# A change to a kernel

A Trainium2 kernel in Tile for eight cores. Each change is traced through the code before it is run; then its result is given, and at the end why.

## The inputs

From the reference program:

~~~python
D_MODEL = 1024
BATCH = 1
SEQ = 512
DEPTH = 2
N_MIXERS = 2
N_A = (DEPTH + 1) // 2
N_B = DEPTH // 2
HG_EXPAND = 128
HG_HEADS = D_MODEL // 128
HG_FDIM = HG_HEADS * HG_EXPAND
HG_VDIM = D_MODEL // HG_HEADS
HG_CHUNK = 64
FOX_HEAD_DIM = 64
FOX_HEADS = D_MODEL // FOX_HEAD_DIM
FOX_BLOCK = 128
D_FF = 4 * D_MODEL
N_MOD = 6
EPS = 1e-6
kernel_name = "hybrid_hgrn2_fox_adaln_block"
_drawn_inputs = setup_float32
def setup_float32(seed: int = 0) -> dict:
    key = jax.random.key(0)
    ks = jax.random.split(key, 20)
    D, F = D_MODEL, HG_FDIM
    nrm = jax.random.normal
    return {
        "x": nrm(ks[0], (BATCH, SEQ, D), jnp.float32),
        "c": nrm(ks[1], (BATCH, D), jnp.float32),
        "w_mod": nrm(ks[2], (DEPTH, D, N_MOD * D), jnp.float32) * (0.5 * D ** -0.5),
        "b_mod": nrm(ks[3], (DEPTH, N_MOD * D), jnp.float32) * 0.02,
        "norm1_w": 1.0 + 0.05 * nrm(ks[4], (DEPTH, D), jnp.float32),
        "norm2_w": 1.0 + 0.05 * nrm(ks[5], (DEPTH, D), jnp.float32),
        "hg_w_in": nrm(ks[6], (N_A, D, 2 * F + 2 * D), jnp.float32) * D ** -0.5,
        "hg_w_out": nrm(ks[7], (N_A, D, D), jnp.float32) * D ** -0.5,
        "hg_lb": 0.5 * nrm(ks[8], (DEPTH + 1, F), jnp.float32),
        "hg_gn_w": 1.0 + 0.05 * nrm(ks[9], (N_A, HG_VDIM), jnp.float32),
        "fox_w_in": nrm(ks[10], (N_B, D, 4 * D + FOX_HEADS), jnp.float32) * D ** -0.5,
        "fox_b_f": jax.random.uniform(ks[11], (N_B, FOX_HEADS), jnp.float32, 1.0, 4.0),
        "fox_qn_w": 1.0 + 0.05 * nrm(ks[12], (N_B, FOX_HEAD_DIM), jnp.float32),
        "fox_kn_w": 1.0 + 0.05 * nrm(ks[13], (N_B, FOX_HEAD_DIM), jnp.float32),
        "fox_w_out": nrm(ks[14], (N_B, D, D), jnp.float32) * D ** -0.5,
        "mlp_w1": nrm(ks[15], (DEPTH, D, D_FF), jnp.float32) * D ** -0.5,
        "mlp_w2": nrm(ks[16], (DEPTH, D_FF, D), jnp.float32) * D_FF ** -0.5,
        "final_w": 1.0 + 0.05 * nrm(ks[17], (D,), jnp.float32),
    }
def setup_float32(seed=0):
    import zlib
    import numpy as np
    out = dict(_drawn_inputs(seed))
    spreads = {}
    factors = {'norm1_w': 3.949,
     'hg_lb': 8.0,
     'hg_gn_w': 4.854,
     'fox_qn_w': 21.494,
     'fox_kn_w': 8.0,
     'norm2_w': 4.5}
    for name, (base, spread) in spreads.items():
        noise = np.random.default_rng([zlib.crc32(name.encode()), seed]).standard_normal(out[name].shape)
        drawn = base * np.exp(spread * noise) if base else spread * noise
        out[name] = __import__('jax').numpy.asarray(drawn.astype(out[name].dtype))
    for name, factor in factors.items():
        out[name] = (out[name] * factor).astype(out[name].dtype)
    return out
def setup_inputs():
    return {k: jnp.asarray(v).astype(jnp.bfloat16) for k, v in setup_float32(0).items()}
~~~

## The kernel

This version passes the check below. Parts that the changes do not touch are left out, as marked.

~~~python
import numpy as np
import concourse.bass as bass
from concourse import mybir
AF = mybir.ActivationFunctionType
ALU = mybir.AluOpType
AX = mybir.AxisListType
BF = mybir.dt.bfloat16
F32 = mybir.dt.float32
G = [list(range(8))]
R8 = ("core_a", "core_b", "hbm")
EPS = 1e-6
D, S = 1024, 512
NH = 2
N = S // NH
NB = N // 128
def input_shard_spec():
    return {
        "x": (None, None, R8),
        "c": (None, R8),
        "w_mod": (None, R8, None),
        "hg_w_out": (None, None, R8),
        "hg_lb": (None, R8),
        "fox_b_f": (None, R8),
        "fox_w_out": (None, None, R8),
        "mlp_w1": (None, None, R8),
        "mlp_w2": (None, R8, None),
    }
# ... lines 28 to 45 left out
def kernel(tc, ins, outs):
    nc = tc.nc
    from contextlib import ExitStack
    es = ExitStack()
    with es:
        cp = es.enter_context(tc.tile_pool(name="cp", bufs=1))
        wk = es.enter_context(tc.tile_pool(name="wk", bufs=2))
        pp = es.enter_context(tc.tile_pool(name="pp", bufs=1, space=bass.MemoryType.PSUM))
        ET = mybir.EngineType
        with tc.manual_schedule(engines={ET.PE, ET.Activation, ET.DVE, ET.Pool, ET.SP}):
            _body(tc, nc, ins, outs, cp, wk, pp)
def _body(tc, nc, ins, outs, cp, wk, pp):
    import ml_dtypes
    C = _consts()
    V, SC, PE, PL = nc.vector, nc.scalar, nc.tensor, nc.gpsimd
    ctr = [0]
    def nm(p):
        ctr[0] += 1
        return f"{p}_{ctr[0]}"
    def sb(shape, dt=F32, name="t"):
        return cp.tile(shape, dt, name=nm(name))
    def wt(shape, dt=F32, tag="t", bufs=2):
        return wk.tile(shape, dt, name=nm(tag), tag=tag, bufs=bufs)
    def ps(tag="mm", bufs=4, shape=(128, 512), dt=F32):
        return pp.tile(list(shape), dt, name=nm(tag), tag=tag, bufs=bufs)
    def psb():
        return ps("mm", 2)
    def psf():
        return ps("fl", 1)
    def psa():
        return ps("at", 2)
    def pss():
        return ps("sm", 1)
    def pso():
        return ps("o", 2)
    def warm(n, alloc=psf):
        p = alloc()
        for _ in range(n):
            PE.matmul(p[:], lhsT=onesb[:, 0:128], rhs=onesb[:], start=True, stop=True)
# ... lines 85 to 89 left out
    def ld(out, in_):
        nc.sync.dma_start(out=out, in_=in_)
    def gate(ap):
        V.memset(ap, 0.0)
# ... lines 94 to 107 left out
    def load_hw(i):
        sec = (1, 0, 3, 2)[i]
        ld(hw[:, :, i * 128:(i + 1) * 128], hwd[:, :, bass.ds(pid_sp * 128 + sec * 1024, 128)])
# ... lines 111 to 126 left out
    AT = sb([128, 4, 128], BF, "AT")
    PL.memset(AT[:], 0.0)
    hbrow, mbrow0, mbrow1, fbrow = (sb([128, n], BF, "brow") for n in (512, 512, 512, 514))
    PL.memset(hbrow[:], 0.0)
    splts = [sb([128, NB, 128], BF, "spl") for _ in range(NH)]
    th = sb([128, 1], F32, "cth")
    SC.activation(th[:], c_col[:], AF.Tanh, scale=0.5)
    ch = sb([128, 1], F32, "ch")
    V.tensor_scalar(ch[:], th[:], 0.5, 0.5, op0=ALU.mult, op1=ALU.add)
    cact = sb([128, 1], BF, "cact")
    V.tensor_mul(cact[:], ch[:], c_col[:])
# ... lines 138 to 149 left out
    def open_exchanges(which, tiles, views=()):
        if "cm" in coll:
            coll["cm"].__exit__(None, None, None)
        if which is None:
            return
        coll["dst"] = {k: t[:] for k, t in tiles.items()}
        n = len(tiles)
        if views:
            for k, f in views.items():
                coll["dst"][k] = f(tiles)
        coll["cm"] = tc.collective(replica_groups=G, shared_outs=[t[:] for t in tiles.values()], sems=len(coll["dst"]), stream="x")
        coll["cc"] = coll["cm"].__enter__()
        coll["sem"] = dict(zip(coll["dst"], coll["cc"].sems))
    def send(key, src, a2a=False):
        cc, dst, sem = coll["cc"], coll["dst"][key], coll["sem"][key]
        if a2a:
            inc = cc.remote_dma_broadcast_einops(dst, src, remote_sem=sem, rearrange="R p S f -> S p R f")
        else:
            inc = cc.remote_dma_broadcast_einops(dst, src, remote_sem=sem, repeat="R p f -> S p R f")
        cc.wait_inc(sem, inc, acquire=[dst])
        return dst
    def big(tag):
        return wt([128, 8, N], BF, tag, 4)
    def small():
        return wt([128, 8, NB], F32, "sse", 12)
# ... lines 175 to 184 left out
    xsse = send("xss", xss[:])
    mod = [sb([128, 48], F32, "mod") for _ in range(2)]
    pmod_tile = [None]
    def mod_mm(l, a, b, p=None):
        o_ = a
        if p is None:
            p = pss()
            pmod_tile[0] = p
        else:
            o_ = 0
        for m in range(a, b):
            PE.matmul(p[:, m - o_:m - o_ + 1], lhsT=wmod[l][:, m * 128:(m + 1) * 128], rhs=cact[:], start=True, stop=True)
        return p[:, 0:b - o_]
    def mod_out(p):
        mine = sb([128, p.shape[1]], F32, "mmine")
        V.tensor_copy(mine[:], p)
        return mine[:]
    def mod_recv(l, a, b, every):
        msum = sb([128, b - a], F32, "msum")
        V.tensor_reduce(msum[:], every.rearrange("p r f -> p f r"), axis=AX.X, op=ALU.add)
        V.tensor_add(mod[l][:, a:b], msum[:], bmod[l][:, a:b])
    mev = send("mod0a", mod_out(mod_mm(0, 0, 16)))
    for t in (mbrow0, mbrow1, fbrow):
        PL.memset(t[:], 0.0)
# ... lines 209 to 225 left out
    ld(ho[:], ins["hg_w_out"][0].rearrange("(k p) c -> p k c", p=128))
    w1 = [sb([128, 8, 512], BF, "w1")]
    w2 = [sb([128, 4, 1024], BF, "w2") for _ in range(2)]
    ld(w1[0][:], ins["mlp_w1"][0].rearrange("(k p) c -> p k c", p=128))
    ld(w2[0][:], ins["mlp_w2"][0].rearrange("(k p) c -> p k c", p=128))
    ld(wmod[1][:], ins["w_mod"][1])
# ... lines 232 to 238 left out
    PE.matmul(p[:, 0:128], lhsT=rows[:], rhs=identb, start=True, stop=True)
    cols = sb([128, 128], F32, "cols")
    V.tensor_copy(cols[:], p[:, 0:128])
    bmod = [cols[:, 0:48], cols[:, 48:96]]
    n1w = [cols[:, 96:104], cols[:, 104:112]]
    n2w = [cols[:, 112:120], cols[:, 120:128]]
    p = pss()
    PE.matmul(p[:, 0:3], lhsT=lrow[:], rhs=identb[0:3, 0:3], start=True, stop=True)
# ... lines 247 to 257 left out
    oml = sb([128, 1], F32, "oml")
    V.tensor_scalar(oml[:], lb[:], -1.0, 1.0, op0=ALU.mult, op1=ALU.add)
    fb = sb([128, 1], F32, "fb")
    V.tensor_scalar(fb[:], oml[:], 0.5, None, op0=ALU.mult)
# ... lines 262 to 266 left out
    V.tensor_scalar(kb[:], oml[:], -0.25, None, op0=ALU.mult)
    warm(7, pso)
    def own(dst, src, k):
        tmp = sb([128, k, 8], F32, "owntmp")
        V.tensor_mul(tmp[:], src.rearrange("p (m k) -> p m k", k=8), oneh[:].unsqueeze(1).to_broadcast([128, k, 8]))
        V.tensor_reduce(dst, tmp[:], axis=AX.X, op=ALU.add)
    def split_cols(rc, nb):
        hl = wt([128, 2, nb], BF, f"hl{nb}")
        V.tensor_copy(hl[:, 0, :], rc)
        V.tensor_sub(hl[:, 1, :], rc, hl[:, 0, :])
        return hl
    def bcast_cols(p2, hl, nb):
        for b in range(nb):
            for i in range(2):
                PE.matmul(p2[:, b * 128:(b + 1) * 128], lhsT=hl[:, i, b:b + 1].to_broadcast([128, 128]), rhs=identb, start=(i == 0), stop=(i == 1))
    def stats_0(sse, nb=NB):
        ss = wt([128, nb], F32, f"ss{nb}")
        V.tensor_reduce(ss[:], sse.rearrange("p r b -> p b r"), axis=AX.X, op=ALU.add)
        var = wt([128, nb], F32, f"var{nb}")
        V.tensor_scalar(var[:], ss[:], 1.0 / D, EPS, op0=ALU.mult, op1=ALU.add)
        r = wt([128, nb], F32, f"rs{nb}")
        PL.tensor_tensor(r[:], var[:], pwr[:, 0:nb], op=ALU.pow)
        return var, r, nb
    def stats_1(a):
        var, r, nb = a
        sd = wt([128, nb], BF, f"sd{nb}")
        V.tensor_mul(sd[:], var[:], r[:])
        return r, sd, split_cols(r[:], nb)
    def stats_a(sse, nb=NB):
        return stats_1(stats_0(sse, nb))
    def stats_act(sse, nb=NB, split=True):
        ss = wt([128, nb], F32, f"ss{nb}")
        V.tensor_reduce(ss[:], sse.rearrange("p r b -> p b r"), axis=AX.X, op=ALU.add)
        lv = wt([128, nb], F32, f"var{nb}")
        SC.activation(lv[:], ss[:], AF.Ln, bias=epscol[:], scale=1.0 / D)
        r = wt([128, nb], F32, f"rs{nb}")
        SC.activation(r[:], lv[:], AF.Exp, scale=-0.5)
        sd = wt([128, nb], BF, f"sd{nb}")
        SC.activation(sd[:], lv[:], AF.Exp, scale=0.5)
        return r, sd, split_cols(r[:], nb) if split else None
    def stats_b(a, nb=NB, alloc=pss, act=True, rb=True):
# ... lines 308 to 312 left out
        for b in range(nb):
            PE.matmul(p[:, b * 128:(b + 1) * 128], lhsT=sd[:, b:b + 1].to_broadcast([128, 128]), rhs=identb, start=True, stop=True)
        std_row = wt([128, nb * 128], BF, f"std_row{nb}", 1 if nb == 4 else 2)
        if act:
            V.tensor_copy(std_row[:], p[:, 0:nb * 128])
        r_bc = wt([128, nb * 128], F32, f"r_bc{nb}", 1 if nb == 4 else 2)
        if act and rb:
            SC.activation(r_bc[:], p2[:, 0:nb * 128], AF.Copy)
        return dict(r=r[:], std_row=std_row, r_bc=r_bc, p=p, p2=p2)
    st0 = stats_0(xsse, 4)
    mod_recv(0, 0, 16, mev)
    A1 = sb([128, 8], F32, "A1")
    V.tensor_scalar(A1[:], mod[0][:, 8:16], 1.0, None, op0=ALU.add)
    V.tensor_mul(A1[:], A1[:], n1w[0])
    shb = {}
    def make_sh(l, i):
        t = sb([128, 8], BF, "shb")
        V.tensor_copy(t[:], mod[l][:, 24 * i:24 * i + 8])
        shb[l, i] = t
    for k in range(8):
        if k % 4 == 3:
# ... lines 334 to 338 left out
    st0 = stats_1(st0)
    def bias_cols(sh, w, chunks, ncol, rows=True):
        p = pss()
        for m in chunks:
            mw = min(128, ncol - m * 128)
            for k in range(8):
                PE.matmul(p[0:mw, m:m + 1], lhsT=w[:, k, m * 128:m * 128 + mw], rhs=sh[:, k:k + 1], start=(k == 0), stop=(k == 7))
        if not rows:
            bf = sb([128, 4], F32, "bcolf")
            V.tensor_copy(bf[:], p[:, 0:4])
            return bf
        bc = sb([128, 5], BF, "bcol")
        lo, hi = chunks[0], min(chunks[-1] + 1, 4)
        V.tensor_copy(bc[:, lo:hi], p[:, lo:hi])
        if chunks[-1] == 4:
            V.tensor_copy(bc[0:ncol - 512, 4:5], p[0:ncol - 512, 4:5])
        return bc
    def bias_rows(bc, r, chunks, ncol, act=False):
        p = pss()
        for m in chunks:
            if m < 4:
                PE.matmul(p[:, m * 128:(m + 1) * 128], lhsT=bc[:, m:m + 1].to_broadcast([128, 128]), rhs=identb, start=True, stop=True)
        lo, hi = chunks[0] * 128, min(chunks[-1] + 1, 4) * 128
        if act:
# ... lines 363 to 365 left out
        if chunks[-1] == 4:
            mw = ncol - 512
            p = psf()
            PE.matmul(p[0:1, 0:mw], lhsT=bc[0:mw, 4:5], rhs=identb[0:mw, 0:mw], start=True, stop=True)
            V.tensor_copy(r[0:1, 512:ncol], p[0:1, 0:mw])
    def mm8(p, w, c0, cn, xa):
        for k in range(8):
            PE.matmul(p, lhsT=w[:, k, c0:c0 + cn], rhs=xa[:, k, :], start=(k == 0), stop=False)
    def r1(p, c0, cn, brow, std_row):
        PE.matmul(p, lhsT=brow[:, c0:c0 + cn], rhs=std_row[:], start=False, stop=True)
    def mm8_tok(p, w, c0, cn, xa, b):
        for k in range(8):
            PE.matmul(p, lhsT=xa[:, k, b * 128:(b + 1) * 128], rhs=w[:, k, c0:c0 + cn], start=(k == 0), stop=False)
    def r1_tok(p, c0, cn, brow, std_row, b):
        PE.matmul(p, lhsT=std_row[:, b * 128:(b + 1) * 128], rhs=brow[:, c0:c0 + cn], start=False, stop=True)
    xa = xT
    pf = psb()
    def pfk(*ks):
        for k in ks:
            PE.matmul(pf[:], lhsT=hw[:, k, 0:128], rhs=xa[:, k, :], start=(k == 0), stop=False)
    pfk(0, 1)
    bc0 = bias_cols(shb[0, 0], hw, [0, 1], 512)
    pfk(2, 3, 4, 5, 6, 7)
    st = stats_b(st0, 4)
    r_bc, std_row, r = st["r_bc"], st["std_row"], st["r"]
    bias_rows(bc0, hbrow, [0, 1], 512)
    pq = psb()
    def pqk(*ks):
        for k in ks:
            PE.matmul(pq[:], lhsT=hw[:, k, 128:256], rhs=xa[:, k, :], start=(k == 0), stop=False)
    pqk(0, 1, 2, 3)
    r1(pf[:], 0, 128, hbrow, std_row)
    zf = sb([128, S], F32, "zf4")
    for h in range(NH):
        sl = slice(h * N, (h + 1) * N)
        V.tensor_mul(zf[:, sl], pf[:, sl], r_bc[:, sl])
        SC.activation(zf[:, sl], zf[:, sl], AF.Tanh, scale=0.5)
    bc1 = bias_cols(shb[0, 0], hw, [2, 3], 512)
    pqk(4, 5, 6, 7)
    bias_rows(bc1, hbrow, [2, 3], 512)
    r1(pq[:], 128, 128, hbrow, std_row)
    T = sb([128, S], F32, "T4")
    V.tensor_scalar(T[:], zf[:], fb[:], fa[:], op0=ALU.mult, op1=ALU.add)
    KLs = [wt([128, S], BF, "KL4", 8)]
    SC.activation(KLs[0][:], zf[:], AF.Identity, bias=ka[:], scale=kb[:])
# ... lines 411 to 416 left out
    def tview(t, b_):
        return t[:].rearrange("p (n two b) -> p n two b", two=2, b=b_)
    def grow(src, lev, side, tag, bufs):
        b_ = 1 << (lev - 1)
        n2 = S // (2 * b_)
        t3 = tots[lev - 1][:].rearrange("p (n two) -> p n two", two=2)
        dst = wt([128, S], BF, tag, bufs)
        V.tensor_mul(tview(dst, b_)[:, :, side, :], tview(src, b_)[:, :, side, :], t3[:, :, 1 - side:2 - side].to_broadcast([128, n2, b_]))
        SC.activation(tview(dst, b_)[:, :, 1 - side, :], tview(src, b_)[:, :, 1 - side, :], AF.Copy)
        return dst
    def klev():
        lev = len(KLs)
        if lev < 8:
            KLs.append(grow(KLs[-1], lev, 0, "KL4", 8))
# ... lines 431 to 439 left out
    for i in range(2):
        pv = psa()
        for b in range(2 * i, 2 * i + 2):
            mm8_tok(pv[:, (b % 2) * 128:(b % 2 + 1) * 128], hw, 384, 128, xa, b)
            r1_tok(pv[:, (b % 2) * 128:(b % 2 + 1) * 128], 384, 128, hbrow, std_row, b)
        pvs.append(pv)
    QR = wt([128, S], BF, "QR4", 3)
    V.scalar_tensor_tensor(QR[:], tq[:], 1.0, zq[:], op0=ALU.add, op1=ALU.mult)
    q2 = wt([128, S], BF, "QR4", 3)
    V.tensor_mul(q2[:], QR[:], T[:])
    pa = [psb() for _ in range(2)]
    pmod = mod_mm(0, 16, 48)
    pcol = pmod_tile[0][:, 64:75]
    PE.matmul(pcol, lhsT=rows2[:], rhs=identb[0:11, 0:11], start=True, stop=True)
    def diag(lev, q, k):
        for g in range(16):
            blk, i = g // 4, g % 4
            o_ = (blk % 2) * 192 + lev * 32
            PE.matmul(pa[blk // 2][32 * i:32 * i + 32, o_:o_ + 32], lhsT=k[:, g * 32:(g + 1) * 32], rhs=q[:, g * 32:(g + 1) * 32], start=True, stop=True, tile_position=(0, 32 * i))
    diag(0, QR, KLs[0])
    QR = q2
    p67 = pso()
    pg = psf()
    def pgk(k):
        PE.matmul(pg[:], lhsT=hw[:, k, 256:384], rhs=xa[:, k, :], start=(k == 0), stop=False)
    for lev in range(1, 8):
        nQ = grow(QR, lev, 1, "QR4", 3)
        klev()
        KL = KLs[lev - 1]
        if lev <= 5:
            diag(lev, QR, KL)
            pgk(lev - 1)
        elif lev == 6:
            for g in range(8):
                o_ = (g // 2) * 32
                PE.matmul(p67[64 * (g % 2):64 * (g % 2) + 32, o_:o_ + 32], lhsT=KL[:, g * 64:g * 64 + 32], rhs=QR[:, g * 64 + 32:g * 64 + 64], start=True, stop=True, tile_position=(0, 64 * (g % 2)))
        else:
            for g in range(4):
                PE.matmul(p67[0:64, 128 + g * 64:192 + g * 64], lhsT=KL[:, g * 128:g * 128 + 64], rhs=QR[:, g * 128 + 64:g * 128 + 128], start=True, stop=True)
        QR = nQ
    KL = KLs[7]
    tot = tots[7]
    bl = lambda t, i: t[:, i * 128:(i + 1) * 128]
    q3 = sb([128, 128], BF, "q3")
    PL.tensor_scalar(q3[:], bl(QR, 3), tot[:, 2:3], None, op0=ALU.mult)
    k0 = sb([128, 128], BF, "k0")
    PL.tensor_scalar(k0[:], bl(KL, 0), tot[:, 1:2], None, op0=ALU.mult)
    px = pso()
    for i in range(2):
        PE.matmul(bl(px, i), lhsT=bl(KL, 2 * i), rhs=bl(QR, 2 * i + 1), start=True, stop=True)
    pgk(5)
    pgk(6)
    for i in range(2):
        SC.activation(AT[64 * i:64 * i + 32, :, 64 * i + 32:64 * i + 64], p67[64 * i:64 * i + 32, 0:128].rearrange("p (b t) -> p b t", b=4), AF.Copy)
    SC.activation(AT[0:64, :, 64:128], p67[0:64, 128:384].rearrange("p (b t) -> p b t", b=4), AF.Copy)
    x01 = sb([128, 2, 128], BF, "x01")
    def put_v(b):
        SC.activation(v[:, b, :], pvs[b // 2][:, (b % 2) * 128:(b % 2 + 1) * 128], AF.Copy, scale=r[:, b:b + 1])
    put_v(0)
    put_v(1)
    SC.activation(x01[:], px[:, 0:256].rearrange("p (i t) -> p i t", i=2), AF.Copy)
    put_v(2)
    put_v(3)
    am = sb([128, 4, 6, 32], F32, "am")
    a32 = sb([128, 4, 32], BF, "a32")
    zg = sb([128, S], BF, "zg4")
    tg = sb([128, S], BF, "tg4")
    gatet = sb([128, S], BF, "gate4")
    half = lambda t, h: t[:, h * N:(h + 1) * N]
    def fine_mask(i):
        V.tensor_mul(am[:, 2 * i:2 * i + 2, :, :], pa[i][:, 0:384].rearrange("p (b l t) -> p b l t", b=2, l=6), maskb.unsqueeze(1).to_broadcast([128, 2, 6, 32]))
    def fine_sum(i):
        with nc.allow_low_precision(reason="one level is nonzero per entry"):
            V.tensor_reduce(a32[:, 2 * i:2 * i + 2, :], am[:, 2 * i:2 * i + 2, :, :].rearrange("p b l t -> p b t l"), axis=AX.X, op=ALU.add)
    def fine_put(i):
        for j in range(4):
            sl = slice(32 * j, 32 * j + 32)
            V.tensor_copy(AT[sl, 2 * i:2 * i + 2, sl], a32[sl, 2 * i:2 * i + 2, :])
    def gate_z(h):
        V.tensor_mul(half(zg, h), half(pg, h), half(r_bc, h))
        SC.activation(half(tg, h), half(zg, h), AF.Tanh, scale=0.5)
    po = [None] * NH
    o = [None] * NH
    def out_blocks(h):
        po[h] = pso()
        for b in range(2):
            blk = 2 * h + b
            mm = [(v[:, blk, :], AT[:, blk, :])]
            if b == 1:
                mm.append((v[:, blk - 1, :], x01[:, h, :]))
            if h == 1:
                mm += [(v[:, i, :], xh[:, i, b * 128:(b + 1) * 128]) for i in range(2)]
            for i, (l_, r_) in enumerate(mm):
                PE.matmul(bl(po[h], b), lhsT=l_, rhs=r_, start=(i == 0), stop=(i == len(mm) - 1))
        sq = wt([128, N], BF, "sq")
        SC.activation(sq[:], po[h][:, 0:N], AF.Square)
        return sq
    def out_stat(sq):
        pm = pss()
        for b in range(NB):
            PE.matmul(pm[:, b:b + 1], lhsT=bl(sq, b), rhs=onesb[:, 0:1], start=True, stop=True)
        ms = wt([128, NB], F32, "oms")
        V.tensor_scalar(ms[:], pm[:, 0:NB], 1.0 / 128.0, EPS, op0=ALU.mult, op1=ALU.add)
        rso = wt([128, NB], F32, "rso")
        PL.tensor_tensor(rso[:], ms[:], pwr[:, 0:NB], op=ALU.pow)
        return rso
    def out_bc(rso):
        hl = split_cols(rso[:], NB)
        pb = psa()
        bcast_cols(pb, hl, NB)
        return pb
    def out_send(h, pb):
        gg = wt([128, N], F32, "gg")
        V.scalar_tensor_tensor(gg[:], pb[:, 0:N], gnh[:], half(gatet, h), op0=ALU.mult, op1=ALU.mult)
        o2 = wt([128, N], BF, "o2")
        V.tensor_mul(o2[:], po[h][:, 0:N], gg[:])
        o[h] = send(f"o{h}", o2[:])
    def gate_t(h):
        V.scalar_tensor_tensor(half(gatet, h), half(tg, h), 1.0, half(zg, h), op0=ALU.add, op1=ALU.mult)
    fine_mask(0)
    fine_sum(0)
    fine_put(0)
    fine_mask(1)
    ph = psa()
    for i, kk in enumerate((k0[:], bl(KL, 1))):
        for j, qq in enumerate((bl(QR, 2), q3[:])):
            PE.matmul(bl(ph, 2 * i + j), lhsT=kk, rhs=qq, start=True, stop=True)
    xh = sb([128, 2, 256], BF, "xh")
    SC.activation(xh[:], ph[:].rearrange("p (i t) -> p i t", i=2), AF.Copy)
    sq0 = out_blocks(0)
    pgk(7)
    r1(pg[:], 256, 128, hbrow, std_row)
    fine_sum(1)
    fine_put(1)
    mine0 = mod_out(pmod)
    cols2 = sb([128, 11], F32, "cols2")
    V.tensor_copy(cols2[:], pcol)
    mev = send("mod0b", mine0)
    rso0 = out_stat(sq0)
    gate_z(0)
    sq1 = out_blocks(1)
    pmod1 = psb()
    mod_mm(1, 0, 16, pmod1)
    gate_z(1)
    rso1 = out_stat(sq1)
    mod_mm(1, 16, 32, pmod1)
    gnh = sb([128, 1], F32, "gnh")
    V.tensor_scalar(gnh[:], cols2[:, 8:9], 0.5, None, op0=ALU.mult)
    pb0 = out_bc(rso0)
    gate_t(0)
    mod_mm(1, 32, 48, pmod1)
    pb1 = out_bc(rso1)
    out_send(0, pb0)
    gate_t(1)
    out_send(1, pb1)
    mod_recv(0, 16, 48, mev)
    make_sh(0, 1)
    qncol = sb([128, 1], F32, "qncol")
    V.tensor_scalar(qncol[:], cols2[:, 9:10], 0.125, None, op0=ALU.mult)
    kncol = cols2[:, 10:11]
    fw = wt([128, 8, 514], BF, "xf", 1)
    fwd = ins["fox_w_in"][0].rearrange("(k p) c -> p k c", p=128)
    causb = cst2[:, 0:128]
    bdb = cst2[:, 128:256]
    selb = cst2[:, 256:512].rearrange("p (h m) -> p h m", h=2)
    trif = sb([128, 128], F32, "trif")
    V.tensor_copy(trif[:], cst2[:, 512:640])
    onecol = sb([128, 1], F32, "onecol")
    V.memset(onecol[:], 1.0)
    def load_fw(i):
        sec = (0, 1, 3, 2)[i]
        gate(fw[0:1, 0, i * 128:i * 128 + 1])
        ld(fw[:, :, i * 128:(i + 1) * 128], fwd[:, :, bass.ds(pid_sp * 128 + sec * 1024, 128)])
    w1.append(wt([128, 8, 512], BF, "hw1", 1))
    mev1 = send("mod1", mod_out(pmod1[:, 0:48]))
    warm(7, psa)
    own_nw = sb([128, 4], F32, "own_nw")
    own(own_nw[:], cols[:, 96:128], 4)
    own_fw = sb([128, 1], F32, "own_fw")
    own(own_fw[:], cols2[:, 0:8], 1)
    dcat = sb([128, 2, 128], BF, "dcat")
    diagfw = dcat[:, 0, :]
    V.tensor_scalar(diagfw, identb, own_fw[:], None, op0=ALU.mult)
    PL.tensor_copy(dcat[:, 1, :], identb)
    gcat = sb([128, 2, 128], BF, "gcat")
    modo = [sb([128, 6], F32, "modo") for _ in range(2)]
    Aown = {}
    def make_A(l, i, w):
        t = sb([128, 1], F32, "Aown")
        V.tensor_scalar(t[:], modo[l][:, 3 * i + 1:3 * i + 2], 1.0, None, op0=ALU.add)
        V.tensor_mul(t[:], t[:], w)
        Aown[l, i] = t
    own(modo[0][:], mod[0][:], 6)
    make_A(0, 1, own_nw[:, 2:3])
    xres = {h: xown[:, h * N:(h + 1) * N] for h in range(NH)}
    xe, sse, gr2s, recvs, r2s = {}, {}, {}, {}, {}
    def sumsq(x, h, alloc=pss):
        nb = 1 if h in ("q0", "q1") else NB
        if alloc is not pss:
            yield
        sq = wt([128, nb * 128], BF, "sq" if nb == NB else "sqq")
        SC.activation(sq[:], x, AF.Square)
        yield
        p = alloc()
        for b in range(nb):
            PE.matmul(p[:, b:b + 1], lhsT=sq[:, b * 128:(b + 1) * 128], rhs=onesb[:, 0:1], start=True, stop=True)
        ssp = wt([128, nb], F32, f"ssp{nb}")
        V.tensor_copy(ssp[:], p[:, 0:nb])
        sse[h] = send(f"t{h}", ssp[:])
    def send_x(h, A, alloc=pss):
        x = xres[h]
        xa = wt([128, N], BF, "xa")
        V.tensor_scalar(xa[:], x, A, None, op0=ALU.mult)
        xe[h] = send(f"x{h}", xa[:])
        yield from sumsq(x, h, alloc)
    def send_final(h):
        x = xa = xres[h]
        n = 128 if h in ("q0", "q1") else N
        yield
        p = pso()
        for b in range(n // 128):
            PE.matmul(p[:, b * 128:(b + 1) * 128], lhsT=xa[:, b * 128:(b + 1) * 128], rhs=diagfw, start=True, stop=True)
        xt = wt([128, n], BF, "xt" if n == N else "xtq")
        V.tensor_copy(xt[:], p[:, 0:n])
        xe[h] = send(f"x{h}", xt[:])
        yield from sumsq(x, h)
    def outproj(h, w, g, A, alloc=pso, split=False):
        p = alloc()
        for k in range(8):
            if split and k == 4:
                yield
            PE.matmul(p[:, 0:N], lhsT=w[:, k, :], rhs=o[h][:, k, :], start=(k == 0), stop=(k == 7))
        yield
        xn = wt([128, N], F32, "xn", 2)
        V.scalar_tensor_tensor(xn[:], p[:, 0:N], g, xres[h], op0=ALU.mult, op1=ALU.add)
        xres[h] = xn[:]
        yield from send_x(h, A)
    def mlpsum(h, A, alloc=pss):
        p = pso()
        n = 128 if h in ("q0", "q1") else N
        for k in range(8):
            PE.matmul(p[:, 0:n], lhsT=identb, rhs=recvs[h][:, k, :], start=(k == 0), stop=(k == 7))
        if alloc is not pss:
            yield
        y = wt([128, n], F32, "tf")
        V.tensor_mul(y[:], p[:, 0:n], gr2s[h])
        if alloc is not pss:
            yield
        xn = wt([128, n], F32, "xn2", 2) if A is not None else wt([128, n], BF, "xa" if n == N else "xaq")
        V.tensor_add(xn[:], y[:], xres[h])
        xres[h] = xn[:]
        if alloc is not pss:
            yield
        yield from (send_final(h) if A is None else send_x(h, A, alloc))
    def x_tokens(h):
        xb = wt([128, N], BF, "varrow")
        PL.tensor_copy(xb[:], xres[h])
        yield
        p = pso()
        for b in range(NB):
            PE.matmul(p[:, b * 256:(b + 1) * 256], lhsT=xb[:, b * 128:(b + 1) * 128], rhs=dcat[:].rearrange("p a b -> p (a b)"), start=True, stop=True)
        xT = wt([128, 512], F32, "ms", 1)
        SC.activation(xT[:], p[:], AF.Copy)
        r2s["x"] = xT[:].rearrange("p (b a f) -> p b a f", b=NB, a=2)
    def tok_sum(q, h):
        xT, r2, k_ = r2s["x"], r2s[h][:, q:q + 1], f"q{q}"
        pA, pB = pso(), psa()
        for i, p in ((1, pB), (0, pA)):
            for k in range(8):
                PE.matmul(p[:, 0:128], lhsT=recvs[k_][:, k, :], rhs=gcat[:, i, :], start=(k == 0), stop=(k == 7))
        xs = wt([128, N], F32, "zf")[:, 0:128]
        V.scalar_tensor_tensor(xs, pB[:, 0:128], r2, xT[:, q, 1, :], op0=ALU.mult, op1=ALU.add)
        sq = wt([128, N], BF, "sq")[:, 0:128]
        ssp = wt([128, 1], F32, "ssp1")
        SC.activation(sq, xs, AF.Square, accum_out=ssp[:])
        sse[k_] = send(f"t{k_}", ssp[:])
        xt = wt([128, 128], BF, "xtq")
        V.scalar_tensor_tensor(xt[:], pA[:, 0:128], r2, xT[:, q, 0, :], op0=ALU.mult, op1=ALU.add)
        xe[k_] = send(f"x{k_}", xt[:])
    def mlp(h, l, brow, g, alloc, early, quarters=False, banks=None):
        xa = xe[h]
        a2 = wt([128, 4, N], BF, "a2")
        pl = [alloc() for _ in range(2)] if banks is None else {}
        st, zt = {}, {}
        def z(m):
            if m % 2 == 0:
                zt[0] = wt([128, 512], BF, "ar")
            t = zt[0][:, (m % 2) * N:(m % 2 + 1) * N]
            V.scalar_tensor_tensor(t, st["std_row"][:], brow[:, m:m + 1], pl[m][:, 0:N], op0=ALU.mult, op1=ALU.add)
            V.scalar_tensor_tensor(a2[:, m, :], t, 0.0, t, op0=ALU.max, op1=ALU.mult)
        def up(m, ks=range(8)):
            if banks is not None:
                if ks[0] == 0:
                    pl[m] = banks[m]()
                for k in ks:
                    PE.matmul(pl[m][:, 0:N], lhsT=w1[l][:, k, m * 128:(m + 1) * 128], rhs=xa[:, k, :], start=(k == 0), stop=(k == 7))
                return
            for k in ks:
                PE.matmul(pl[m // 2][:, (m % 2) * N:(m % 2 + 1) * N], lhsT=w1[l][:, k, m * 128:(m + 1) * 128], rhs=xa[:, k, :], start=(k == 0 and m % 2 == 0), stop=False)
        def act(i):
            for j in range(2):
                m = 2 * i + j
                PE.matmul(pl[i][:, j * N:(j + 1) * N], lhsT=brow[:, m * 128:(m + 1) * 128], rhs=st["std_row"][:], start=False, stop=(j == 1))
            ar = wt([128, 512], BF, "ar")
            SC.activation(ar[:], pl[i][:], AF.Relu)
            V.tensor_mul(a2[:, 2 * i:2 * i + 2, :], ar[:], ar[:])
        up(0, range(4))
        yield "u0"
        sta = stats_act(sse[h], split=quarters) if l else stats_a(sse[h])
# ... lines 749 to 789 left out
        def make_gr2():
            V.scalar_tensor_tensor(gr2[:], st["r_bc"][:], g, st["r_bc"][:], op0=ALU.mult, op1=ALU.mult)
        part = wt([128, 8, N], BF, "part", 1)
        if quarters:
            tq = [slice(q * 128, (q + 1) * 128) for q in range(2)]
            pq_ = [part[:].rearrange("p r f -> p (r f)").rearrange("p (q r f) -> p q r f", q=2, r=8)[:, q] for q in range(2)]
            def down(p, q, m0, n, kk):
                for kh in (kk[:2], kk[2:]):
                    for j in range(n):
                        for k in kh:
                            PE.matmul(p[:, j * 128:(j + 1) * 128], lhsT=w2[l][:, k, (m0 + j) * 128:(m0 + j + 1) * 128], rhs=a2[:, k, tq[q]], start=(k == 0 and j == 0), stop=(k == 3 and j == n - 1))
            def dst(q, m0, n):
                return pq_[q][:, m0:m0 + n, :].rearrange("p r f -> p (r f)")
            pA, pB, pB2, pC = alloc(), psf(), psb(), psb()
            down(pA, 0, 0, 4, (0, 1))
            down(pB, 0, 4, 2, (0, 1))
# ... lines 806 to 828 left out
        def down(p, i, kk):
            for j in range(2):
                m = 2 * i + j
                for k in kk:
                    PE.matmul(p[:, j * N:(j + 1) * N], lhsT=w2[l][:, k, m * 128:(m + 1) * 128], rhs=a2[:, k, :], start=(k == 0 and j == 0), stop=(k == 3 and j == 1))
# ... lines 834 to 867 left out
    class fox_proj:
        def __init__(s, h, brow):
            s.h, s.brow, s.xa, s.t0 = h, brow, xe[h], h * N
        def v(s, b):
            if b == 0:
                s.pv = psb()
            for k in range(8):
                PE.matmul(s.pv[:, b * 130:b * 130 + 130], lhsT=s.xa[:, k, b * 128:(b + 1) * 128], rhs=fw[:, k, 384:514], start=(b == 0 and k == 0), stop=False)
        def st0(s):
            s.st = stats_0(sse[s.h])
        def k(s, a=0, b=8):
            if a == 0:
                s.pk = [psf() if s.h else psb(), None]
            for k in range(a, b):
                PE.matmul(s.pk[0][:, 0:N], lhsT=fw[:, k, 128:256], rhs=s.xa[:, k, :], start=(k == 0), stop=False)
        def st1(s):
            s.st = stats_1(s.st)
        def st1a(s):
            var, r, nb = s.st
            s.sd = wt([128, nb], BF, f"sd{nb}")
            V.tensor_mul(s.sd[:], var[:], r[:])
        def st1b(s):
            var, r, nb = s.st
            s.hl = wt([128, 2, nb], BF, f"hl{nb}")
            V.tensor_copy(s.hl[:, 0, :], r[:])
        def st1c(s):
            var, r, nb = s.st
            V.tensor_sub(s.hl[:, 1, :], r[:], s.hl[:, 0, :])
            s.st = (r, s.sd, s.hl)
        def st2(s, part=None):
            if part in (None, 0):
                st = stats_b(s.st, alloc=pso if s.h else pss, act=part is None)
                s.r_bc, s.std_row, s.r, s.sp_, s.p2 = st["r_bc"], st["std_row"], st["r"], st["p"], st["p2"]
            if part == 1:
                V.tensor_copy(s.std_row[:], s.sp_[:, 0:N])
            if part == 2:
                SC.activation(s.r_bc[:], s.p2[:, 0:N], AF.Copy)
        def zp(s):
            for b in range(NB):
                PE.matmul(s.pv[:, b * 130:b * 130 + 130], lhsT=s.std_row[:, b * 128:(b + 1) * 128], rhs=s.brow[:, 384:514], start=False, stop=(b == NB - 1))
            s.zz = wt([128, NB, 2], F32, "zz")
        def z(s):
            s.zp()
            s.zv(0)
            s.zv(1)
            s.za()
        def var(s):
            s.varrow = wt([128, N], BF, "varrow")
            V.tensor_mul(s.varrow[:], s.std_row[:], s.std_row[:])
        def zv(s, b):
            if 1:
                V.scalar_tensor_tensor(s.zz[:, b, :], s.pv[:, b * 130 + 128:b * 130 + 130], s.r[:, b:b + 1], bfbc[:], op0=ALU.mult, op1=ALU.add)
        def za(s, i=None):
            if i != 1:
                s.az = wt([128, NB, 2], F32, "az")
                V.scalar_tensor_tensor(s.az[:], s.zz[:], -1.0, s.zz[:], op0=ALU.mult, op1=ALU.max)
            if i != 0:
                V.tensor_scalar(s.zz[:], s.zz[:], 0.0, None, op0=ALU.min)
        def q(s, a=0, b=8):
            if a == 0:
                s.pk[1] = psb() if s.h else psa()
            for k in range(a, b):
                PE.matmul(s.pk[1][:, 0:N], lhsT=fw[:, k, 0:128], rhs=s.xa[:, k, :], start=(k == 0), stop=False)
        def kb(s, i=0):
            PE.matmul(s.pk[i][:, 0:N], lhsT=s.brow[:, 128 - 128 * i:256 - 128 * i], rhs=s.std_row[:], start=False, stop=True)
        def sq(s, i):
            if i == 0:
                s.sqt = wt([128, 512], BF, "osq4", 1)
            SC.activation(s.sqt[:, i * N:(i + 1) * N], s.pk[i][:, 0:N], AF.Square)
        def ls(s, i):
            if i == 0:
                SC.activation(s.az[:], s.az[:], AF.Exp, scale=-1.0)
            else:
                SC.activation(s.az[:], s.az[:], AF.Ln, bias=1.0)
        def vf(s):
            for b in range(NB):
                SC.activation(vF[:, s.h * NB + b, :].rearrange("p (h c) -> p h c", h=2)[:, :, 0:64], s.pv[:, b * 130:b * 130 + 128].rearrange("p (h c) -> p h c", h=2), AF.Copy, scale=s.r[:, b:b + 1])
# ... lines 945 to 957 left out
        def F2(s):
            s.pF = pss()
            PE.matmul(s.pF[:, 0:4], lhsT=trif[:], rhs=s.src[:, 0:4], start=True, stop=False)
            PE.matmul(s.pF[:, 0:4], lhsT=onecol[:].to_broadcast([128, 128]), rhs=s.src[:, 4:8], start=False, stop=True)
        def g(s, a, b):
            if a == 0:
                s.pg = pso()
            for k in range(a, b):
                PE.matmul(s.pg[:, 0:N], lhsT=fw[:, k, 256:384], rhs=s.xa[:, k, :], start=(k == 0), stop=False)
            if b == 8:
                r1(s.pg[:, 0:N], 256, 128, s.brow, s.std_row)
        def pm(s, i):
            sl = slice(i * N, (i + 1) * N)
            PE.matmul(s.pk[i][:, N:2 * N], lhsT=bdb, rhs=s.sqt[:, sl], start=True, stop=False)
            PE.matmul(s.pk[i][:, N:2 * N], lhsT=epsmat[:], rhs=s.varrow[:], start=False, stop=True)
        def ms(s, i, j=None):
            if i == 0 and j != 1:
                s.mst = wt([128, 512], F32, "ms", 1)
            sl = slice(i * N, (i + 1) * N)
            if j != 1:
                SC.activation(s.mst[:, sl], s.pk[i][:, N:2 * N], AF.Ln)
            if j != 0:
                SC.activation(s.mst[:, sl], s.mst[:, sl], AF.Exp, scale=-0.5)
        def Fc(s):
            s.fc = wt([128, NB, 2], F32, "Fc")
            V.tensor_copy(s.fc[:], s.pF[:, 0:2 * NB].rearrange("p (b h) -> p b h", h=2))
            s.splt = splts[s.h]
            V.tensor_copy(s.splt[:, :, 0:2], s.pF[:, 0:2 * NB].rearrange("p (b h) -> p b h", h=2))
        def sp(s):
            hi, mid, lo = (s.splt[:, :, 2 * i:2 * i + 2] for i in range(3))
            res = wt([128, NB, 2], F32, "fsrc2")
            PL.tensor_sub(res[:], s.fc[:], hi)
            PL.tensor_sub(mid, s.fc[:], hi)
            PL.tensor_sub(lo, res[:], mid)
        def kn(s, i):
            sl = slice(64 * i, 64 * i + 64)
            V.scalar_tensor_tensor(kT[i][sl, s.t0:s.t0 + N], s.pk[0][sl, 0:N], kncol[sl, :], s.mst[sl, 0:N], op0=ALU.mult, op1=ALU.mult)
        def qn(s):
            qns[s.h] = wt([128, N], BF, "qn")
            V.scalar_tensor_tensor(qns[s.h][:], s.pk[1][:, 0:N], qncol[:], s.mst[:, N:2 * N], op0=ALU.mult, op1=ALU.mult)
        def nf(s):
            pF = pss()
            for b in range(NB):
                PE.matmul(pF[:, b * 128:(b + 1) * 128], lhsT=s.splt[:, b, :], rhs=identb, start=True, stop=True)
            SC.activation(nf[:, s.t0:s.t0 + N], pF[:, 0:N], AF.Copy)
        def sg0(s):
            s.zg = wt([128, N], F32, "zf")
            V.tensor_mul(s.zg[:], s.pg[:, 0:N], s.r_bc[:])
        def sge(s):
            SC.activation(s.zg[:], s.zg[:], AF.Exp, scale=-1.0)
        def sg1(s, e=PL):
            if e is PL:
                s.sge()
            e.tensor_scalar(s.zg[:], s.zg[:], 1e15, 1.0, op0=ALU.min, op1=ALU.add)
        def sg2(s, i):
            if i == 0:
                SC.activation(s.zg[:], s.zg[:], AF.Ln)
            else:
                s.gate = wt([128, N], BF, "gate")
                SC.activation(s.gate[:], s.zg[:], AF.Exp, scale=-1.0)
    class fox_attn:
        def __init__(s, h):
            s.h, s.qn, s.first = h, qns[h], True
            s.tiles = [[(b, 0), (b, 1)] for b in range(NB)] if h == 0 else [[(b, hd)] for b in range(NB) for hd in range(2)]
            s.S, s.X = {}, {}
            s.po = None
        def dims(s, i):
            b = s.tiles[i][0][0]
            qb = s.h * NB + b
            return len(s.tiles[i]), b, qb, (qb + 1) * 128
        def score(s, i, alloc):
            n, b, qb, L = s.dims(i)
            p = alloc()
            for j, (_, hd) in enumerate(s.tiles[i]):
                pj = p[:, j * L:(j + 1) * L]
                PE.matmul(pj, lhsT=s.qn[:, b * 128:(b + 1) * 128], rhs=kT[hd][:, 0:L], start=True, stop=False)
                PE.matmul(pj, lhsT=selb[:, hd, :], rhs=nf[:, 0:L], start=False, stop=False)
                PE.matmul(p[:, j * L + L - 128:(j + 1) * L], lhsT=identb, rhs=causb, start=False, stop=True)
            s.S[i] = p
        def mx(s, i):
            n, b, qb, L = s.dims(i)
            p = s.S[i]
            nmx = wt([128, 2], F32, "nmx", 4)
            V.tensor_reduce(nmx[:, 0:n], p[:, 0:n * L].rearrange("p (j l) -> p j l", j=n), axis=AX.X, op=ALU.max, negate=True)
            s.S[i] = (p, nmx)
        def ex(s, i):
            n, b, qb, L = s.dims(i)
            p, nmx = s.S[i]
            pr = wt([128, S], BF, "pr", 3)
            ls = wt([128, 2], F32, "ls", 4)
            for j in range(n):
                SC.activation(pr[:, j * L:(j + 1) * L], p[:, j * L:(j + 1) * L], AF.Exp, bias=nmx[:, j:j + 1], accum_out=ls[:, j:j + 1])
            s.S[i] = (pr, ls)
        def rcp(s, i):
            n, b, qb, L = s.dims(i)
            pr, ls = s.S[i]
            rl = wt([128, 2], F32, "rl", 4)
            V.reciprocal(rl[:, 0:n], ls[:, 0:n])
            s.S[i] = (pr, rl)
        def norm(s, i, rcp=True):
            if rcp:
                s.rcp(i)
            n, b, qb, L = s.dims(i)
            pr, rl = s.S[i]
            dgs = []
            for j in range(n):
                dg = wt([128, 128], BF, "dg", 4)
                V.tensor_scalar(dg[:], identb, rl[:, j:j + 1], None, op0=ALU.mult)
                dgs.append(dg)
            s.S[i] = (pr, dgs)
        def probs(s, i):
            n, b, qb, L = s.dims(i)
            pr, dgs = s.S[i]
            pt = psa()
            for j in range(n):
                for kb_ in range(qb + 1):
                    c0 = j * L + kb_ * 128
                    PE.matmul(pt[:, c0:c0 + 128], lhsT=pr[:, c0:c0 + 128], rhs=dgs[j][:], start=True, stop=True)
            s.S[i] = pt
        def pt(s, i, e=None):
            n, b, qb, L = s.dims(i)
            pT = wt([128, S], BF, "pT", 3)
            if e is V:
                V.tensor_copy(pT[:, 0:n * L], s.S[i][:, 0:n * L])
            else:
                SC.activation(pT[:, 0:n * L], s.S[i][:, 0:n * L], AF.Copy)
            s.X[i] = pT
        def outp(s, i):
            n, b, qb, L = s.dims(i)
            if s.po is None:
                s.po = pso()
            for j, (_, hd) in enumerate(s.tiles[i]):
                for kb_ in range(qb + 1):
                    c0 = j * L + kb_ * 128
                    PE.matmul(s.po[:, b * 128:(b + 1) * 128], lhsT=vF[:, kb_, 128 * hd:128 * hd + 128], rhs=s.X[i][:, c0:c0 + 128],
                              start=s.first, stop=(i == len(s.tiles) - 1 and j == n - 1 and kb_ == qb))
                    s.first = False
        def og(s):
            og = wt([128, N], BF, "o2")
            V.tensor_mul(og[:], s.po[:, 0:N], s.gate[:])
            o[s.h] = send(f"o{s.h}", og[:])
    def final(h):
        nb = 1 if h in ("q0", "q1") else NB
        ss = wt([128, nb], F32, f"ss2{nb}")
        V.tensor_reduce(ss[:], sse[h].rearrange("p r b -> p b r"), axis=AX.X, op=ALU.add)
        r = wt([128, nb], F32, f"fr{nb}")
        SC.activation(r[:], ss[:], AF.Ln, bias=epscol[:], scale=1.0 / D)
        SC.activation(r[:], r[:], AF.Exp, scale=-0.5)
        yield
        ev = xe[h].rearrange("p r (b f) -> p b r f", b=nb)
        for b in range(nb):
            if b:
                yield
            ot = ots[:, 2 + int(h[1]) if nb == 1 else b]
            if h == "q1":
                V.tensor_scalar(ot[:, 0:7, :], ev[:, b, 0:7, :], r[:, b:b + 1], None, op0=ALU.mult)
                SC.activation(ot[:, 7:8, :], ev[:, b, 7:8, :], AF.Copy, scale=r[:, b:b + 1])
            else:
                V.tensor_scalar(ot[:], ev[:, b, :, :], r[:, b:b + 1], None, op0=ALU.mult)
            t0 = (N + 128 * int(h[1]) if nb == 1 else h * N) + b * 128
            nc.sync.dma_start(out=outs[0][0, t0:t0 + 128, :], in_=ot.rearrange("p r f -> p (r f)"))
    def step(g, n=1):
        for _ in range(n):
            if next(g, 0) == 0:
                return False
        return True
    def run(g):
        while step(g):
            pass
    op = [outproj(h, ho, modo[0][:, 2:3], Aown[0, 1][:]) for h in range(NH)]
    mbrow = [mbrow0, mbrow1]
    A4 = [0, 1, 2, 3]
    A5 = [0, 1, 2, 3, 4]
    step(op[0], 2)
    step(op[1], 2)
    bc = bias_cols(shb[0, 1], w1[0], [0, 1, 2, 3], 512)
    run(op[0])
    run(op[1])
    warm(2)
    bias_rows(bc, mbrow[0], A4, 512)
    load_fw(0)
    gate(fw[0:1, 0, 512:513])
    ld(fw[:, :, 512:514], fwd[:, :, bass.ds(pid_sp * 2 + 4096, 2)])
    load_fw(1)
    load_fw(2)
    load_fw(3)
    gate(w1[1][0:1, 0, 0:1])
    ld(w1[1][:], ins["mlp_w1"][1].rearrange("(k p) c -> p k c", p=128))
    open_exchanges("B", {"a0": big("exB"), "x0": big("exB"), "a1": big("exB"), "x1": big("exB"), "t0": small(), "t1": small()})
    warm(5)
    m0 = mlp(0, 0, mbrow[0], modo[0][:, 5:6], psb, False)
    step(m0, 2)
    step(m0, 4)
    m1 = mlp(1, 0, mbrow[0], modo[0][:, 5:6], psa, True)
    step(m1, 2)
    step(m0, 3)
    mod_recv(1, 0, 48, mev1)
    own(modo[1][:], mod[1][:], 6)
    make_A(1, 0, own_nw[:, 1:2])
    make_A(1, 1, own_nw[:, 3:4])
    make_sh(1, 0)
    make_sh(1, 1)
    run(m0)
    gate(w2[1][0:1, 0, 0:1])
    ld(w2[1][:], ins["mlp_w2"][1].rearrange("(k p) c -> p k c", p=128))
    step(m1, 2)
    bc = bias_cols(shb[1, 0], fw, A5, 514)
    step(m1)
    bias_rows(bc, fbrow, A5, 514)
    step(m1)
    bcol1 = bias_cols(shb[1, 1], w1[1], A4, 512, False)
    s0 = mlpsum(0, Aown[1, 0][:])
    step(s0)
    step(m1, 2)
    run(s0)
    run(m1)
    SC.preload_act_table_set("natural_log_exp_and_others")
    s1 = mlpsum(1, Aown[1, 0][:], psa)
    f0 = fox_proj(0, fbrow)
    f0.v(0)
    f0.st0()
    f0.v(1)
    f0.k()
    f0.st1()
    f0.st2()
    f0.var()
    f0.g(0, 3)
    step(s1)
    f0.kb(0)
    f0.sq(0)
    f0.zp()
    f0.q(0, 4)
    f0.pm(0)
    f0.q(4, 8)
    f0.kb(1)
    step(s1)
    f0.zv(0)
    f0.zv(1)
    step(s1)
    f0.za(0)
    step(s1)
    f0.za(1)
    f0.ms(0, 0)
    f0.ls(0)
    f0.ls(1)
    f0.sq(1)
    f0.ms(0, 1)
    step(s1)
    f0.F1()
    f0.F2()
    f0.pm(1)
    f0.ms(1)
    f0.vf()
    f0.kn(0)
    f0.Fc()
    f0.sp()
    run(s1)
    f0.kn(1)
    f0.g(3, 8)
    f0.qn()
    f0.sg0()
    f1 = fox_proj(1, fbrow)
    f0.nf()
    f1.v(0)
    f0.sge()
    f1.k(0, 3)
    f1.st0()
    a0 = fox_attn(0)
    a0.score(0, psa)
    a0.mx(0)
    f1.st1a()
    f0.sg1(V)
    f1.st1b()
    f1.st1c()
    a0.ex(0)
    a0.score(1, psa)
    f0.sg2(0)
    open_exchanges("C", {"o0": big("exA"), "o1": big("exA"), "x0": big("exA"), "x1": big("exA"), "t0": small(), "t1": small()})
    a0.mx(1)
    a0.ex(1)
    f1.k(3, 8)
    f1.st2(0)
    a0.norm(0)
    a0.probs(0)
    a0.pt(0)
    f1.st2(1)
    f1.kb(0)
    f1.sq(0)
    a0.norm(1)
    f1.var()
    f1.v(1)
    f1.zp()
    f1.zv(0)
    f1.zv(1)
    f1.za()
    f0.sg2(1)
    a0.gate = f0.gate
    a0.probs(1)
    a0.pt(1)
    f1.pm(0)
    f1.ms(0, 0)
    f1.ls(0)
    f1.ms(0, 1)
    f1.ls(1)
    f1.st2(2)
# ... lines 1263 to 1276 left out
    for i in range(2):
        PL.tensor_scalar(gcat[:, i, :], dcat[:, i, :], modo[1][:, 5:6], None, op0=ALU.mult)
    f1.kn(1)
    f1.g(0, 8)
# ... lines 1281 to 1283 left out
    f1.vf()
    op = [outproj(h, fo, modo[1][:, 2:3], Aown[1, 1][:], pso) for h in range(NH)]
    a1 = fox_attn(1)
    step(op[0])
    a1.score(0, psa)
    step(op[0])
    a1.mx(0)
    a1.ex(0)
    a1.score(1, psa)
    a1.mx(1)
    a1.ex(1)
    run(op[0])
    a1.score(2, psf)
    a1.score(3, psb)
    a1.norm(0)
    a1.probs(0)
# ... lines 1300 to 1305 left out
    a1.ex(3)
    m0 = mlp(0, 1, bcol1, modo[1][:, 5:6], psb, False, False, (psb, psb, psf, psa))
    step(m0)
    a1.probs(1)
# ... lines 1310 to 1327 left out
    def quarter(key, q):
        return lambda tiles: tiles[key][:].rearrange("p r f -> p (r f)").rearrange("p (q r f) -> p q r f", q=2, r=8)[:, q]
# ... lines 1330 to 1335 left out
    run(m0)
    m1 = mlp(1, 1, bcol1, modo[1][:, 5:6], psa, "mid", True, (psa, psa, psb, psb))
    xtok = x_tokens(1)
    step(xtok)
# ... lines 1340 to 1366 left out
~~~

## The check

Each version is built for the chip and then run in the instruction-level simulator with its race detector on. The run must end, and the outputs must be finite and agree with the reference within bounds. A version can fail by a data race, a semaphore race, a deadlock, NaN or inf, wrong values, a read of memory that it has not written, or a refusal by the build. The simulator fills memory that was never written with NaN and refuses most reads of bytes that still belong to an earlier tile. Tile gives a tile its slot at its first write; tiles of one tag take their slots in the order in which the code first writes them, while other ready work may be reordered; a deadlock over slots is found when the kernel is built.

## Change 1, to the kernel above

~~~diff
--- before.py
+++ after.py
@@ -560,39 +560,51 @@
     fine_sum(0)
     fine_put(0)
     fine_mask(1)
+    sq0 = out_blocks(0)
     ph = psa()
     for i, kk in enumerate((k0[:], bl(KL, 1))):
         for j, qq in enumerate((bl(QR, 2), q3[:])):
             PE.matmul(bl(ph, 2 * i + j), lhsT=kk, rhs=qq, start=True, stop=True)
     xh = sb([128, 2, 256], BF, "xh")
     SC.activation(xh[:], ph[:].rearrange("p (i t) -> p i t", i=2), AF.Copy)
-    sq0 = out_blocks(0)
-    pgk(7)
-    r1(pg[:], 256, 128, hbrow, std_row)
     fine_sum(1)
-    fine_put(1)
     mine0 = mod_out(pmod)
     cols2 = sb([128, 11], F32, "cols2")
     V.tensor_copy(cols2[:], pcol)
+    fine_put(1)
+    rso0 = out_stat(sq0)
+    pgk(7)
+    r1(pg[:], 256, 128, hbrow, std_row)
     mev = send("mod0b", mine0)
-    rso0 = out_stat(sq0)
+    sq1 = out_blocks(1)
     gate_z(0)
-    sq1 = out_blocks(1)
+    gate_z(1)
     pmod1 = psb()
     mod_mm(1, 0, 16, pmod1)
-    gate_z(1)
+    warm(3, psb)
+    pb0 = out_bc(rso0)
+    gate_t(0)
     rso1 = out_stat(sq1)
-    mod_mm(1, 16, 32, pmod1)
     gnh = sb([128, 1], F32, "gnh")
     V.tensor_scalar(gnh[:], cols2[:, 8:9], 0.5, None, op0=ALU.mult)
-    pb0 = out_bc(rso0)
-    gate_t(0)
-    mod_mm(1, 32, 48, pmod1)
-    pb1 = out_bc(rso1)
+    mod_mm(1, 16, 32, pmod1)
     out_send(0, pb0)
     gate_t(1)
+    pb1 = out_bc(rso1)
+    mod_mm(1, 32, 48, pmod1)
+    own_nw = sb([128, 4], F32, "own_nw")
+    own(own_nw[:], cols[:, 96:128], 4)
     out_send(1, pb1)
     mod_recv(0, 16, 48, mev)
+    modo = [sb([128, 6], F32, "modo") for _ in range(2)]
+    Aown = {}
+    def make_A(l, i, w):
+        t = sb([128, 1], F32, "Aown")
+        V.tensor_scalar(t[:], modo[l][:, 3 * i + 1:3 * i + 2], 1.0, None, op0=ALU.add)
+        V.tensor_mul(t[:], t[:], w)
+        Aown[l, i] = t
+    own(modo[0][:], mod[0][:], 6)
+    make_A(0, 1, own_nw[:, 2:3])
     make_sh(0, 1)
     qncol = sb([128, 1], F32, "qncol")
     V.tensor_scalar(qncol[:], cols2[:, 9:10], 0.125, None, op0=ALU.mult)
@@ -612,9 +624,7 @@
         ld(fw[:, :, i * 128:(i + 1) * 128], fwd[:, :, bass.ds(pid_sp * 128 + sec * 1024, 128)])
     w1.append(wt([128, 8, 512], BF, "hw1", 1))
     mev1 = send("mod1", mod_out(pmod1[:, 0:48]))
-    warm(7, psa)
-    own_nw = sb([128, 4], F32, "own_nw")
-    own(own_nw[:], cols[:, 96:128], 4)
+    warm(3, psa)
     own_fw = sb([128, 1], F32, "own_fw")
     own(own_fw[:], cols2[:, 0:8], 1)
     dcat = sb([128, 2, 128], BF, "dcat")
@@ -622,15 +632,6 @@
     V.tensor_scalar(diagfw, identb, own_fw[:], None, op0=ALU.mult)
     PL.tensor_copy(dcat[:, 1, :], identb)
     gcat = sb([128, 2, 128], BF, "gcat")
-    modo = [sb([128, 6], F32, "modo") for _ in range(2)]
-    Aown = {}
-    def make_A(l, i, w):
-        t = sb([128, 1], F32, "Aown")
-        V.tensor_scalar(t[:], modo[l][:, 3 * i + 1:3 * i + 2], 1.0, None, op0=ALU.add)
-        V.tensor_mul(t[:], t[:], w)
-        Aown[l, i] = t
-    own(modo[0][:], mod[0][:], 6)
-    make_A(0, 1, own_nw[:, 2:3])
     xres = {h: xown[:, h * N:(h + 1) * N] for h in range(NH)}
     xe, sse, gr2s, recvs, r2s = {}, {}, {}, {}, {}
     def sumsq(x, h, alloc=pss):
@@ -1129,8 +1130,8 @@
     A4 = [0, 1, 2, 3]
     A5 = [0, 1, 2, 3, 4]
     step(op[0], 2)
+    bc = bias_cols(shb[0, 1], w1[0], [0, 1, 2, 3], 512)
     step(op[1], 2)
-    bc = bias_cols(shb[0, 1], w1[0], [0, 1, 2, 3], 512)
     run(op[0])
     run(op[1])
     warm(2)
@@ -1144,7 +1145,6 @@
     gate(w1[1][0:1, 0, 0:1])
     ld(w1[1][:], ins["mlp_w1"][1].rearrange("(k p) c -> p k c", p=128))
     open_exchanges("B", {"a0": big("exB"), "x0": big("exB"), "a1": big("exB"), "x1": big("exB"), "t0": small(), "t1": small()})
-    warm(5)
     m0 = mlp(0, 0, mbrow[0], modo[0][:, 5:6], psb, False)
     step(m0, 2)
     step(m0, 4)
~~~

### Trace

1. The diff, hunk by hunk.
 - Mixer output: `out_blocks(0)` (tag "o") goes before `ph`/`xh` (tag "at"). `fine_put(1)` goes after `cols2`. `out_stat(sq0)` (tag "sm") goes before `pgk(7)` (tag "fl"). `out_blocks(1)` and both `gate_z` precede `pmod1` (tag "mm"). A new `warm(3, psb)` takes tag "mm". `out_bc`, `gate_t`, `out_stat(sq1)`, `gnh` and `mod_mm(1, ..)` are re-interleaved.
 - `own_nw`, `modo`, `Aown`, `make_A` and their first uses move up, around `mod_recv(0, 16, 48, mev)`.
 - `warm(7, psa)` becomes `warm(3, psa)`.
 - `bias_cols(shb[0, 1], ..)` (tag "sm") goes before `step(op[1], 2)`.
 - `warm(5)` (tag "fl") is removed.

2. Does `out_blocks(0)` read anything not yet written? For h=0 its operands are `v[:, 0]`, `AT[:, 0]`, `v[:, 1]`, `AT[:, 1]`, `v[:, 0]` and `x01[:, 0]`. The `xh` terms sit under `if h == 1`. `fine_put(0)` writes AT blocks 0 and 1; `put_v` and the `x01` copy come earlier. For h=1, `xh` is bound and written before `sq1 = out_blocks(1)`, and `fine_put(1)`, which fills blocks 2 and 3, also precedes it. Every operand has its writer ahead.

3. Tag "o", two slots: `p67`, `px`, `po[0]`, `po[1]`. `po[0]` reuses p67's slot, whose readers are the two AT copies in the loop and the `AT[0:64..]` copy, all issued earlier. `po[1]` reuses px's, read by the `x01` copy, also earlier. The two later `outproj` tiles wait on the `o2` multiplies, which are written before them.

4. Tag "at", two slots: pvs[0], pvs[1], `ph`, pb0, pb1, the warm tile. `ph` needs `put_v(0)` and `put_v(1)`. pb0 needs `put_v(2)` and `put_v(3)`. pb1 needs the `xh` copy. The warm tile needs pb0's reader, `out_send(0, pb0)`. All precede their waiters in the code.

5. Tag "sm" has one slot, the likeliest place for a cycle. `pmod` and `pcol` share a tile read by `mine0` and by `V.tensor_copy(cols2[:], pcol)`. The new `out_stat(sq0)` comes after both, so its PE write waits on vector instructions already queued. `out_stat(sq1)` then waits on the first `ms`, queued earlier on the vector engine. No loop forms.

6. Tag "mm", two slots: pa[0], pa[1], pmod1, new warm tile. pmod1 waits on `fine_mask(0)`; the warm tile waits on `fine_mask(1)`; both are earlier. Can the warm matmuls clear pmod1's accumulation? They fill the other slot, another bank, and by the Trainium skill's page on PSUM a starting matmul clears bits, not data, only in its own bank. pmod1's columns are also single start/stop matmuls. In `mlp`, the two later tiles wait on the warm writes and on `mod_out(pmod1[:, 0:48])`.

7. Is there a cross-engine cycle with each queue in code order? Vector: fine_sum(1), mine0, cols2, fine_put(1), ms0, zg halves, hl0, gate_t(0), ms1, gnh, gg/o2 of 0, gate_t(1), hl1. PE: out_blocks(0), ph, out_stat(0), pgk(7), r1, out_blocks(1), mod_mm, warm, pb0, out_stat(1), mod_mm, pb1. ms0 needs out_stat(0), which needs `sq0` from ScalarE; zg needs r1; hl0 needs the GpSimd pow of ms0; pb0 needs hl0; ms1 needs out_stat(1), after pb0; pb1 needs hl1. ScalarE runs sq0, xh, sq1, then two tanh; `gate_t(0)` needs only the first tanh. Each arrow points backwards in code order, so the chain drains.

8. Names: `gnh` is built before the first `out_send`. `own(modo[0][:], mod[0][:], 6)` follows `mod_recv(0, 16, 48, mev)`, and columns 0 to 15 came from the earlier receive. `make_A` reads `own_nw`, written earlier. `oneh` is not built in any line between the old and new calls, so it already exists.

9. Sends keep the order mod0b, o0, o1, mod1, and x0, x1, t0, t1. No receive moves ahead of its send, and semaphore keys are unchanged.

10. `step(op[0], 2)` stops after the square, before `p = alloc()` in `sumsq`. So `bias_cols` takes "sm" with no tile pending, and its copy to `bc` frees it before `run(op[0])`. `shb[0, 1]` is already made. Removing `warm(5)` removes a "fl" tile nobody read.

11. Parts of bias_rows, mlp and stats_b are left out; their calls are unmoved relative to the tags above, except bias_cols. The riskiest new access is `out_stat(sq0)` on the single "sm" bank, closed by the `cols2` copy ahead of it. No fault was found; the forecast is a pass.

Verdict before the run: it passes the check (chance of passing: 90 in 100).

### Result

The version passed the check.

## Why change 1 passed

A near version deadlocked:

~~~text
concourse.bass_interp.DeadlockException: Deadlock detected!
Tile sm_138_698 (needed by I-699, InstMatmult from kernel.py::540) is waiting for a slot of tag 'sm' of pool 'pp' (bufs=1); all of that tag's slots are held by sm_111_468.
If the tiles on a line above must be live at the same time, raise bufs= for their tag or give some of them another tag.
Core 0, ins I-700, InstMatmult from kernel.py::540 deadlocked waiting for instruction I-699, InstMatmult from kernel.py::540 to start in instruction I-700
Core 0, ins I-702, InstTensorScalarPtr from kernel.py::542 deadlocked waiting for instruction I-700, InstMatmult from kernel.py::540 to complete in instruction I-702
[cut]
~~~

From that version to this one:

~~~diff
--- before.py
+++ after.py
@@ -569,11 +569,11 @@
     SC.activation(xh[:], ph[:].rearrange("p (i t) -> p i t", i=2), AF.Copy)
     fine_sum(1)
+    mine0 = mod_out(pmod)
+    cols2 = sb([128, 11], F32, "cols2")
+    V.tensor_copy(cols2[:], pcol)
     fine_put(1)
     rso0 = out_stat(sq0)
     pgk(7)
     r1(pg[:], 256, 128, hbrow, std_row)
-    mine0 = mod_out(pmod)
-    cols2 = sb([128, 11], F32, "cols2")
-    V.tensor_copy(cols2[:], pcol)
     mev = send("mod0b", mine0)
     sq1 = out_blocks(1)
~~~

The place that could most easily have broken is tag "sm", which `pss()` allocates with one slot. `pmod = mod_mm(0, 16, 48)` takes that slot and `pcol` is a slice of the same tile, so the slot is free only after its last readers, `V.tensor_copy(mine[:], p)` inside `mod_out(pmod)` and `V.tensor_copy(cols2[:], pcol)`. The moved `rso0 = out_stat(sq0)` opens the next "sm" tile.

In the passing version both copies stand before `out_stat(sq0)`, so the vector engine reaches them without needing `pm`.

The near version has the three lines from `mine0 = mod_out(pmod)` to the `cols2` copy after `out_stat(sq0)` and `r1`. Its message says a new tile `sm_138_698`, needed by a matmul, waits while `sm_111_468` holds the only slot, that a second matmul of the same line waits for that one to start, and that an InstTensorScalarPtr waits for the second to complete. The line numbers fit the `pm` matmul and the `ms` `tensor_scalar` of `out_stat`; the message prints no source names, but moving only the two copies that read `pmod`'s tile removes the deadlock, so the holder is that tile. With engines in code order, `ms` waits for the matmul, the matmul for the slot, and the slot's readers stand behind `ms` on the vector queue.

The rule comes from the message, the slot count and the code order of the engines: in a one-slot tag, with engines in code order, the holder's last reader must precede, on its queue, anything that waits on the next tile.

On a chip. No chip run of this version is shown, and a pass in the simulator leaves that open.

The trace in hindsight. The forecast was right. Step 5 decided it: it named "sm" as the likeliest cycle, and closed it with "The new `out_stat(sq0)` comes after both", which the near version's deadlock confirms as the deciding order.

Step 9's order holds: each `step(op[h], 2)` passes the send of `x{h}` and stops at the yield after the square in `sumsq`, and `t{h}` is sent only in `run(op[h])`, so both versions send x0, x1, t0, t1.

Step 7's in-order chain is consistent with the pass. Step 11 admits that parts of `bias_rows`, `mlp` and `stats_b` are left out; no finding rests on them.

To carry over. When a block that opens a tile in a one-slot PSUM tag is moved earlier, check that every reader of the tile now holding that slot stands, on its own engine's queue, before the first instruction that waits for the new tile.
